# A change to a kernel

A Trainium2 kernel in Tile. Each change is traced through the code before it is run; then its result is given, and at the end why.

## The inputs

From the reference program:

~~~python
D_MODEL = 1024
BATCH = 1
SEQ = 2048
DEPTH = 2
DEC_BATCH = 1
DEC_SEQ = 32
PAST_LEN = 4096
CHUNK = 64
N_A_LAYERS = DEPTH // 2
N_B_LAYERS = DEPTH - N_A_LAYERS
A_HEADS = 8
A_DK = 128
A_DV = 128
A_QK = A_HEADS * A_DK
A_VW = A_HEADS * A_DV
CONV_W = 4
CONV_DIM = 2 * A_QK + A_VW
A_IN = CONV_DIM + A_VW + 2 * A_HEADS
B_Q_HEADS = 16
B_KV_HEADS = 4
B_GROUP = B_Q_HEADS // B_KV_HEADS
B_HD = 64
B_QW = B_Q_HEADS * B_HD
B_KVW = B_KV_HEADS * B_HD
B_IN = 2 * B_QW
WINDOW = 128
WINDOW_CHUNKS = WINDOW // CHUNK
ROPE_DIMS = B_HD // 4
ROPE_THETA = 500000.0
DN_ALPHA = (2 * DEPTH) ** 0.25
DN_BETA = (8 * DEPTH) ** -0.25
LN_EPS = 1e-5
RMS_EPS = 1e-6
kernel_name = 'yoco_gdn_swa_sink_stream_step'
_drawn_inputs = setup_inputs
def setup_inputs(seed: int = 0) -> dict:
    key = jax.random.key(seed)
    ks = jax.random.split(key, 24)
    def nrm(k, shape, scale):
        return jax.random.normal(k, shape, jnp.float32) * scale
    cache_rows = min(WINDOW, PAST_LEN)
    dt = jnp.exp(jax.random.uniform(ks[9], (N_A_LAYERS, A_HEADS), jnp.float32,
                                    minval=math.log(1e-3), maxval=math.log(1e-1)))
    return {
        'x_prompt': nrm(ks[0], (BATCH, SEQ, D_MODEL), 1.0),
        'x_sample': nrm(ks[1], (DEC_BATCH, DEC_SEQ, D_MODEL), 1.0),
        'state_delta': nrm(ks[2], (N_A_LAYERS, DEC_BATCH, A_HEADS, A_DK, A_DV), A_DK ** -0.5),
        'state_conv': nrm(ks[3], (N_A_LAYERS, DEC_BATCH, CONV_W - 1, CONV_DIM), 1.0),
        'cache_k': nrm(ks[4], (DEC_BATCH, cache_rows, B_KV_HEADS, B_HD), 1.0),
        'cache_v': nrm(ks[5], (DEC_BATCH, cache_rows, B_KV_HEADS, B_HD), 1.0),
        'a_w_in': nrm(ks[6], (N_A_LAYERS, D_MODEL, A_IN), D_MODEL ** -0.5),
        'a_conv_w': nrm(ks[7], (N_A_LAYERS, CONV_W, CONV_DIM), CONV_W ** -0.5),
        'a_log': jnp.log(jax.random.uniform(ks[8], (N_A_LAYERS, A_HEADS), jnp.float32, minval=1.0, maxval=16.0)),
        'a_dt_bias': dt + jnp.log(-jnp.expm1(-dt)),
        'a_norm_w': 1.0 + nrm(ks[10], (N_A_LAYERS, A_DV), 0.02),
        'a_w_out': nrm(ks[11], (N_A_LAYERS, A_VW, D_MODEL), (A_VW ** -0.5) * DN_BETA),
        'a_ln_g': 1.0 + nrm(ks[12], (N_A_LAYERS, D_MODEL), 0.02),
        'a_ln_b': nrm(ks[13], (N_A_LAYERS, D_MODEL), 0.02),
        'b_w_kv': nrm(ks[14], (D_MODEL, 2 * B_KVW), D_MODEL ** -0.5),
        'b_w_in': nrm(ks[15], (N_B_LAYERS, D_MODEL, B_IN), D_MODEL ** -0.5),
        'b_sinks': nrm(ks[16], (N_B_LAYERS, B_Q_HEADS), 0.5),
        'b_w_out': nrm(ks[17], (N_B_LAYERS, B_QW, D_MODEL), (B_QW ** -0.5) * DN_BETA),
        'b_ln_g': 1.0 + nrm(ks[18], (N_B_LAYERS, D_MODEL), 0.02),
        'b_ln_b': nrm(ks[19], (N_B_LAYERS, D_MODEL), 0.02),
    }
def setup_inputs(seed=0):
    import zlib
    import numpy as np
    out = dict(_drawn_inputs(seed))
    spreads = {}
    factors = {'a_norm_w': 8.0,
     'a_ln_g': 2.879,
     'a_ln_b': 2.677,
     'b_sinks': 64.0,
     'b_ln_g': 8.416,
     'b_ln_b': 8.252}
    for name, (base, spread) in spreads.items():
        noise = np.random.default_rng([zlib.crc32(name.encode()), seed]).standard_normal(out[name].shape)
        drawn = base * np.exp(spread * noise) if base else spread * noise
        out[name] = __import__('jax').numpy.asarray(drawn.astype(out[name].dtype))
    for name, factor in factors.items():
        out[name] = (out[name] * factor).astype(out[name].dtype)
    return out
~~~

## The kernel

This version passes the check below. Parts that the changes do not touch are left out, as marked.

~~~python
import itertools
import math
from contextlib import ExitStack
import numpy as np
import concourse.bass as bass
import concourse.tile as tile
from concourse import mybir
F32 = mybir.dt.float32
F32R = mybir.dt.float32r
I32 = mybir.dt.int32
AF = mybir.ActivationFunctionType
ALU = mybir.AluOpType
# ... lines 13 to 16 left out
NP = 2048
NS = 32
NT = NP + NS
TB = 416
NB = NT // TB
KC = D // 128
H = 8
# ... lines 24 to 27 left out
NTT = 17
def new_pool(tc, es, name, bufs=1, space=None, side=None):
# ... lines 30 to 35 left out
def fetch_weights(nc, pool, src, queue=None):
    raw = pool.tile([128, KC, 128], F32, tag="w_raw", name="w_raw", bufs=1)
    (queue or nc.sync).dma_start(raw[:], src)
    return raw
def split_fetched(nc, pool, raw, sub):
    hi = pool.tile([128, KC, 128], F32R, tag="w_hi", name="w_hi")
    lo = pool.tile([128, KC, 128], F32R, tag="w_lo", name="w_lo")
    nc.scalar.copy(hi[:], raw[:])
    sub.tensor_tensor(out=lo[:], in0=raw[:], in1=hi[:], op=ALU.subtract)
    return hi, lo
def split_weights(nc, pool, src, sub):
    return split_fetched(nc, pool, fetch_weights(nc, pool, src), sub)
def split_acts(nc, res, b, raws, sub):
    h = res.tile([128, KC, TB], F32R, tag=f"act_hi{b}", name=f"act_hi{b}")
    l = res.tile([128, KC, TB], F32R, tag=f"act_lo{b}", name=f"act_lo{b}")
    for s, raw in raws:
        nc.scalar.copy(h[:, s, :], raw)
        sub.tensor_tensor(out=l[:, s, :], in0=raw, in1=h[:, s, :], op=ALU.subtract)
    return h, l
def project(nc, ps, w, x):
    (hi, lo), (xh, xl) = w, x
    for k in range(KC):
        nc.tensor.matmul(ps, hi[:, k, :], xh[:, k, :], start=(k == 0), stop=False)
        nc.tensor.matmul(ps, hi[:, k, :], xl[:, k, :], start=False, stop=False)
        nc.tensor.matmul(ps, lo[:, k, :], xh[:, k, :], start=False, stop=(k == KC - 1))
        if k % 2 == 1:
            yield 1.13
UNITS = [("v", 0), ("k", 0)] + [(c, j) for j in range(4) for c in "qz"]
SLOTS = ("P1", "P2", "P3", "P4", "P5", "P6", "P7", "P8")
SOURCES = {"v": "w_v", "k": "w_k", "q": "b_w_q", "z": "b_w_z"}
def presplit(nc, pool, I, T):
    V = nc.vector
    def put(src, dst):
        hl = pool.tile([128, 2, 256], F32R, tag="pre_hl", name="pre_hl", bufs=4)
        nc.scalar.copy(hl[:, 0], src)
        V.tensor_tensor(out=hl[:, 1], in0=src, in1=hl[:, 0], op=ALU.subtract)
        nc.sync.dma_start(dst, hl[:].bitcast(F32))
    def outer(i, name, k):
        raw = pool.tile([128, 4, 256], F32, tag="pre_raw", name="pre_raw")
        nc.sync.dma_start(raw[:], I[name][k].rearrange("p (s c) -> p s c", s=4))
        for q in range(4):
            put(raw[:, q], T["wo"][i, k, :, :, q * 256:q * 256 + 256])
            yield
    def unit(n, m):
        kind, j = UNITS[n]
        raw = pool.tile([128, 2, 2, 256], F32, tag="pre_raw", name="pre_raw")
        for c in range(2):
            w = I[SOURCES[kind]][2 * j + c].rearrange("p (h m k) c -> p h m (k c)", h=2, m=2)
            nc.sync.dma_start(raw[:, c], w[:, :, m, :])
        a11, a12, a21, a22 = (raw[:, c, h] for c in range(2) for h in range(2))
        s1, s2 = (pool.tile([128, 256], F32, tag="pre_" + t, name=t) for t in ("s1", "s2"))
        def sum(out, a, b, op):
            V.tensor_tensor(out=out, in0=a, in1=b, op=op)
        def to(slot, src):
            put(src, T["w2"][n, SLOTS.index(slot), :, :, m * 256:m * 256 + 256])
        sum(s1[:], a21, a22, ALU.add)
        to("P1", a11)
        yield
        to("P2", a12)
        yield
        to("P8", a21)
        yield
        to("P4", a22)
        yield
        sum(a21, a11, a21, ALU.subtract)
        to("P5", s1[:])
        yield
        sum(s2[:], s1[:], a11, ALU.subtract)
        to("P7", a21)
        yield
        sum(a12, a12, s2[:], ALU.subtract)
        to("P6", s2[:])
        yield
        to("P3", a12)
        yield
    for k in range(KC):
        yield from outer(0, "a_w_out", k)
    for n in range(len(UNITS)):
        for m in range(2):
            yield from unit(n, m)
    for k in range(KC):
        yield from outer(1, "b_w_out", k)
def block_parts(b):
    lo, hi = b * TB, (b + 1) * TB
    if hi <= NP:
        return [(0, TB, lo)]
    return [(0, NP - lo, lo), (NP - lo, TB, NP)]
def drain(gen):
    for _ in gen:
# ... lines 125 to 131 stand in the diff
        self.ppl = new_pool(tc, left, "p1_psl", 2, PSUM, side="left")
        self.resr = new_pool(tc, right, "p1_resr", 1, side="right")
        self.big = new_pool(tc, mid, "p1_big", 2, side="right")
        self.one = one = new_pool(tc, mid, "p1_one", 1, side="right")
        self.ppr = new_pool(tc, right, "p1_psr", 4, PSUM, side="right")
        self.pt = new_pool(tc, mid, "p1_pt", 2, PSUM, side="right")
        self.turn = 0
        self.convw = one.tile([128, 24, 4], F32, tag="convw", name="convw")
        self.convs = one.tile([128, 24, 3], F32, tag="convs", name="convs")
        self.convo = one.tile([128, 24, 6], F32, tag="convo", name="convo")
        self.sel = one.tile([128, 4, 128], F32, tag="sel", name="sel")
        self.nwh = self.resl.tile([128, 1], F32, tag="nwh", name="nwh")
        raw = one.tile([128, KC, 16], F32, tag="th", name="wab_raw")
        wab = one.tile([128, KC, 32], F32, tag="parts", name="wab")
        nc.scalar.dma_start(raw[:], I["w_ab"])
        nc.gpsimd.memset(wab[:, :, 16:32], 0.0)
        nc.vector.tensor_copy(wab[:, :, 0:16], raw[:])
        self.fold = one.tile([128, 16], F32, tag="fold", name="fold")
# ... lines 150 to 180 stand in the diff
    def qkv(self):
        nc, I, T, G, big, one = self.nc, self.I, self.T, self.G, self.big, self.one
        G["triu"] = one.tile([128, 128], F32, tag="triu", name="triu")
        nc.sync.dma_start(G["triu"][:], I["triu"])
        G["ones"] = one.tile([128, 128], F32, tag="ones", name="ones")
        nc.gpsimd.memset(G["ones"][:], 1.0)
        gtmp = one.tile([128, 8, NTT, H], F32, tag="gtmp", name="gtmp")
        G["cc"] = gtmp[:, 3]
# ... lines 189 to 206 stand in the diff
        for i in range(24):
            kind, h = i // 8, i % 8
            if i < 2:
                R = Rs[i]
            else:
                w = split_weights(nc, self.wp, I["w_in"][i], nc.gpsimd)
                R = self.row(i)
                if i == 23:
                    gate = self.split_gate(nc.gpsimd)
                    first = next(gate)
                for b in range(NB):
                    self.block(R, w, b)
                if i == 23:
                    next(gate)
                    self.gate = itertools.chain([first, None], gate)
            due += 224 / 20 if i >= 4 else 0
            while due >= 1 or i == 23:
                due -= 1
                if next(early, self) is self:
                    break
            nc.gpsimd.tensor_copy(self.convo[:, i, 0:3], R[:, NP:NP + 3])
            nc.gpsimd.tensor_copy(self.convo[:, i, 3:6], R[:, NT + 3:NT + 6])
            y = ys[i] if i < 2 else big.tile([128, NT + 3], F32, tag="y", name="y")
            self.conv(y, R, i, 3 * TB if i < 2 else 0, NT + 3)
            th = one.tile([128, NT + 3], F32, tag="th", name="th")
            nc.scalar.activation(th[:], y[:], AF.Tanh, scale=0.5)
            nc.vector.scalar_tensor_tensor(out=y[:], in0=th[:], scalar=1.0, in1=y[:], op0=ALU.add, op1=ALU.mult)
            dst = T["qkv"[kind]]
            nc.sync.dma_start(dst[0:NTT - 1, :, h, :].rearrange("t p k -> p t k"),
                              y[:, 0:NP].rearrange("p (t k) -> p t k", k=128))
            nc.scalar.dma_start(dst[NTT - 1, :, h, 0:NS], y[:, NP + 3:NP + 3 + NS])
            if kind == 2:
                continue
            nc.scalar.activation(th[:, 0:NP], y[:, 0:NP], AF.Square)
            nc.scalar.activation(th[:, NP:NT], y[:, NP + 3:NP + 3 + NS], AF.Square)
            nc.vector.transpose(R[:, 0:NT], th[:, 0:NT])
            nc.vector.tensor_reduce(out=parts[:, h, :], in_=R[:, 0:NT].rearrange("p (c j) -> p c j", j=32),
                                    axis=AX.X, op=ALU.add)
            if h == 7:
                norms(nc, G, parts, self.sel, kind, one, self.pt)
        nc.sync.dma_start(self.O["conv"][:, :, :], self.convo[:])
    def conv(self, y, R, i, a, z):
        self.nc.scalar.activation(y[:, a:z], R[:, a:z], AF.Copy, scale=self.convw[:, i, 0:1])
        for j in range(1, 4):
            self.nc.vector.scalar_tensor_tensor(out=y[:, a:z], in0=R[:, a + j:z + j], scalar=self.convw[:, i, j:j + 1],
                                                in1=y[:, a:z], op0=ALU.mult, op1=ALU.add)
    def row(self, i):
        R = self.big.tile([128, NT + 6], F32, tag="R", name="R")
        self.nc.gpsimd.memset(R[:, 0:3], 0.0)
        self.nc.gpsimd.tensor_copy(R[:, NP + 3:NP + 6], self.convs[:, i, :])
        return R
    def block(self, R, w, b):
        ps = self.ps()
        drain(project(self.nc, ps[:, :TB], w, self.x[b]))
        for (a, z, tok) in block_parts(b):
            off = tok + 3 if tok < NP else tok + 6
            self.nc.scalar.copy(R[:, off:off + z - a], ps[:, a:z])
    def z(self, blocks, heads, pool, tags, ps, weights, lag=False):
        nc = self.nc
        late = None
        for h in heads:
            w = next(weights)
            for b in blocks:
                p = ps()
                yield from project(nc, p[:, :TB], w, self.x[b])
                th = pool.tile([128, TB], F32, tag=tags[0], name="zth")
                z = pool.tile([128, TB], F32, tag=tags[1], name="z")
                nc.scalar.activation(th[:], p[:, :TB], AF.Tanh, scale=0.5)
                if late:
                    nc.scalar.dma_start(*late)
                nc.vector.tensor_scalar(out=z[:], in0=p[:, :TB], scalar1=self.nwh[:, 0:1], scalar2=None, op0=ALU.mult)
                nc.vector.scalar_tensor_tensor(out=z[:], in0=th[:], scalar=1.0, in1=z[:], op0=ALU.add, op1=ALU.mult)
                store = self.T["z"][h, :, b * TB:(b + 1) * TB], z[:]
                if lag:
                    late = store
                else:
                    nc.sync.dma_start(*store)
                if b == blocks[0]:
                    next(weights)
        if late:
            nc.scalar.dma_start(*late)
    def split_gate(self, sub):
        def fetch(h):
            return fetch_weights(self.nc, self.wp, self.I["w_in"][24 + h])
        w = split_fetched(self.nc, self.wp, fetch(0), sub)
        raw = fetch(1)
        for h in range(8):
            yield w
            if h < 7:
                for t, d in zip(w, self.T["wz"][h]):
                    self.nc.sync.dma_start(d, t[:].rearrange("p k c -> p (k c)").bitcast(F32))
                w = split_fetched(self.nc, self.wp, raw, sub)
                raw = fetch(h + 2) if h < 6 else None
            else:
                self.last, self.next = w, self.kept(0)
            yield
    def kept(self, h):
        w = [self.wp.tile([128, KC, 128], F32R, tag=t, name=t) for t in ("w_hi", "w_lo")]
        for t, d, q in zip(w, self.T["wz"][h], (self.nc.sync, self.nc.scalar)):
            q.dma_start(t[:].rearrange("p k c -> p (k c)").bitcast(F32), d)
        return w
    def kept_gate(self):
        yield
        yield self.last
        yield
        w = self.next
        for h in range(7):
            ahead = self.kept(h + 1) if h < 6 else None
            yield w
            yield
            w = ahead
    def left_ps(self):
        return self.ppl.tile([128, 512], F32, tag="ps", name="ps")
def gates(nc, I, T, G, abT, gtmp, one, pt):
    V = nc.vector
    def bcast(ap):
        return ap.unsqueeze(1).to_broadcast([128, NTT, H])
    al = one.tile([128, H], F32, tag="g_al", name="g_al")
    nc.scalar.dma_start(al[:], I["a_log"].partition_broadcast(128))
    dtb = one.tile([128, H], F32, tag="g_dt", name="g_dt")
    nc.scalar.dma_start(dtb[:], I["dt_bias"].partition_broadcast(128))
    nc.scalar.activation(al[:], al[:], AF.Exp)
    x, e, s, r, w, gc = (gtmp[:, i] for i in range(2, 8))
    V.tensor_tensor(out=x, in0=abT[:, :, 0:8], in1=bcast(dtb), op=ALU.add)
    V.scalar_tensor_tensor(out=e, in0=x, scalar=-1.0, in1=x, op0=ALU.mult, op1=ALU.min)
    nc.scalar.activation(e, e, AF.Exp)
    V.tensor_scalar(out=s, in0=e, scalar1=2.0, scalar2=None, op0=ALU.add)
    V.reciprocal(out=s, in_=s)
    V.tensor_tensor(out=s, in0=s, in1=e, op=ALU.mult)
    V.tensor_tensor(out=w, in0=s, in1=s, op=ALU.mult)
    V.tensor_scalar(out=r, in0=w, scalar1=1.0 / 15.0, scalar2=None, op0=ALU.mult)
    for c in (13, 11, 9, 7, 5, 3):
        V.scalar_tensor_tensor(out=r, in0=r, scalar=1.0 / c, in1=w, op0=ALU.add, op1=ALU.mult)
    V.tensor_scalar(out=r, in0=r, scalar1=1.0, scalar2=2.0, op0=ALU.add, op1=ALU.mult)
    V.tensor_tensor(out=r, in0=r, in1=s, op=ALU.mult)
    V.scalar_tensor_tensor(out=r, in0=x, scalar=0.0, in1=r, op0=ALU.max, op1=ALU.add)
    V.scalar_tensor_tensor(out=r, in0=r, scalar=-1.0, in1=bcast(al), op0=ALU.mult, op1=ALU.mult)
    nc.gpsimd.memset(G["ekd"][:, NTT - 1, :], 0.0)
    nc.scalar.activation(w, abT[:, :, 8:16], AF.Exp, scale=-1.0)
    V.tensor_scalar(out=w, in0=w, scalar1=1.0, scalar2=None, op0=ALU.add)
    V.reciprocal(out=G["cc"], in_=w)
    ps = pt.tile([128, 512], F32, tag="tp", name="g_ps")
    n0 = (NTT - 1) * H
# ... lines 350 to 354 left out
    nc.gpsimd.memset(gc[:, NTT - 1, :], 0.0)
# ... lines 356 to 362 left out
    nc.scalar.activation(G["ekd"][:, 0:NTT - 1, :], gl[:, 0:NTT - 1, :], AF.Exp)
    nc.scalar.activation(G["ekd"][:32, NTT - 1, :], gl[:32, NTT - 1, :], AF.Exp)
    V.tensor_scalar(out=G["ngc"][:], in0=gc, scalar1=-1.0, scalar2=None, op0=ALU.mult)
    for t in range(NTT):
        n = min(128, NT - t * 128)
        tp = pt.tile([128, 512], F32, tag="tp", name="tp")
        nc.tensor.transpose(tp[:H, :n], gc[:n, t, :], G["ident"][:n, :n])
        row = one.tile([H, 128], F32, tag="g_row", name="g_row", bufs=2)
        V.tensor_copy(row[:, :n], tp[:H, :n])
        nc.scalar.dma_start(T["gcum"][t, :, :n], row[:, :n])
# ... lines 373 to 392 left out
def norms(nc, G, parts, sel, kind, one, pt):
    V = nc.vector
    ps = pt.tile([128, 512], F32, tag="tp", name="n_ps")
    pv = ps[:, 0:H * NTT].rearrange("p (h t) -> p h t", h=H)
    for c in range(4):
        m = NTT if c == 0 else NTT - 1
        nc.tensor.matmul(pv[:, :, 0:m], sel[:, c, :], parts[:, :, c::4], start=(c == 0), stop=(c == 3))
    w = H * NTT
# ... lines 401 to 413 left out
def rsqrt_power(nc, G, pool, x, n, w, tag, small=0.0):
# ... lines 415 to 423 left out
class Delta:
    SPLIT = 25
    def __init__(self, tc, es, I, O, T, G):
        self.nc, self.I, self.O, self.T, self.G = tc.nc, I, O, T, G
        nc = tc.nc
        R = "right"
        self.one = one = new_pool(tc, es, "d_one", 1, side=R)
        self.two = new_pool(tc, es, "d_two", 2, side=R)
        self.four = new_pool(tc, es, "d_four", 4, side=R)
        self.sml = new_pool(tc, es, "d_sml", 1, side=R)
        self.keep = self.two
        self.pa = new_pool(tc, es, "d_pa", 2, PSUM, side=R)
        self.pb = new_pool(tc, es, "d_pb", 1, PSUM, side=R)
        self.pc = new_pool(tc, es, "d_pc", 2, PSUM, side=R)
        self.pd = new_pool(tc, es, "d_pd", 1, PSUM, side=R)
# ... lines 439 to 459 left out
    def load(self, ch, name, halves=(0, 1)):
        nc, T, n = self.nc, self.T, ch.n
        ts = slice(ch.t0, ch.t0 + n)
        pool, tag, bufs = (self.sml, "vz", 5) if name in "vz" else (self.four, name, 5 if name == "q" else 4)
        tiles = ch.__dict__.setdefault(name, [])
        for q in halves:
            hs = slice(q * 4, q * 4 + 4)
# ... lines 467 to 472 left out
            tiles.append(t)
    def decays(self, ch):
        nc, V, G = self.nc, self.nc.vector, self.G
        n, ti = ch.n, ch.ti
        ch.E = []
        for q in range(2):
# ... lines 479 to 481 left out
            ch.E.append(E)
# ... lines 483 to 488 left out
    def lower(self, ch):
# ... lines 490 to 493 left out
        for q in range(2):
            hs = slice(q * 4, q * 4 + 4)
# ... lines 496 to 500 left out
        for b in range(n // 32):
            bs = slice(32 * b, 32 * b + 32)
            nc.scalar.copy(nb[bs], ch.npr[bs, :, bs])
        ch.L = self.two.tile([128, 32, 32], F32, tag="L", name="L")
        ch.Tt = self.keep.tile([128, 32, 8], F32, tag="Tt", name="Tt")
        nc.scalar.copy(ch.Tt[:n], self.tinit[:n])
# ... lines 507 to 523 left out
    def turn_k(self, ch):
        nc, G, n = self.nc, self.G, ch.n
        ch.kd = []
        for q in range(2):
# ... lines 528 to 534 left out
            ch.kd.append(kd)
            yield
    def turn_v(self, ch):
        nc, G, n = self.nc, self.G, ch.n
        ch.vn = []
        for q in range(2):
# ... lines 541 to 546 left out
            ch.vn.append(vn)
            yield
    def inside(self, ch):
        nc, V, n = self.nc, self.nc.vector, ch.n
        ch.at = []
        for q in range(2):
            kt, qt, E = ch.k[q], ch.q[q], ch.E[q]
            at = self.four.tile([128, 4, 128], F32, tag="at", name="at")
# ... lines 555 to 558 left out
            ch.at.append(at)
# ... lines 560 to 580 left out
    def invert(self, ch):
# ... lines 582 to 585 left out
        pairs = [(slice(r, r + 32), slice(r + 32, r + 64)) for r in (0, 64)]
# ... lines 587 to 594 left out
        for b in (0, 1):
            bs = slice(32 * b, 32 * b + 32)
            nc.scalar.copy(ta[bs, :, bs], tcf[bs])
# ... lines 598 to 604 left out
        nc.scalar.copy(ta[t0, :, s0], up[t0, :, 0:32])
# ... lines 606 to 612 left out
        low, high = slice(0, 64), slice(64, 128)
# ... lines 614 to 616 left out
        nc.scalar.copy(ta[high, 0:4], y2p[high, 0:4])
        nc.scalar.copy(self.yb[:], y2p[low, 4:8])
        for b in (2, 3, 0, 1):
            bs = slice(32 * b, 32 * b + 32)
            nc.scalar.copy(u[bs, :, bs], ucp[bs])
# ... lines 622 to 637 left out
    def changes(self, ch):
        nc, n = self.nc, ch.n
        ch.vs = []
        for q in range(2):
# ... lines 642 to 645 left out
            nc.scalar.copy(vs[:n], vp[:n])
            ch.vs.append(vs)
            yield
    def seen(self, ch):
# ... lines 650 to 652 left out
        for q in range(2):
            op = self.pd.tile([128, 4, 128], F32, tag="op", name="op")
            for j in range(4):
                nc.tensor.matmul(op[:n, j, :], ch.q[q][:, j, :n], self.S[q][:, j, :], start=(j == 0), stop=False,
                                 skip_group_check=True)
            yield
            for j in range(4):
                nc.tensor.matmul(op[:n, j, :], ch.at[q][:n, j, :n], ch.vs[q][:n, j, :], start=False, stop=(j == 3),
                                 skip_group_check=True)
            o = self.two.tile([128, 4, 128], F32, tag="o", name="o")
            ch.o.append(o)
            nc.scalar.copy(o[:n], op[:n])
            yield
    def advance(self, ch):
        nc, V, G, n = self.nc, self.nc.vector, self.G, ch.n
        sps = []
        for q in range(2):
# ... lines 670 to 672 left out
            sps.append(sp)
# ... lines 674 to 702 left out
        nc, V, T, n = self.nc, self.nc.vector, self.T, ch.n
# ... lines 704 to 711 left out
    def run(self, chunks, S, first, second, side, done):
        V, P = self.nc.vector, self.nc.gpsimd
        none = iter(())
        at = lambda i: chunks[i] if 0 <= i < len(chunks) else None
# ... lines 716 to 754 left out
        for i in range(len(chunks) + 1):
# ... lines 756 to 827 left out
            if i in (11, 12):
                second.step()
# ... lines 830 to 841 left out
    def save(self, name):
        for q in range(2):
            self.nc.sync.dma_start(self.O[name][q * 4:q * 4 + 4].rearrange("h p v -> p h v"), self.S[q][:])
    def sampled(self, pool):
        S = []
        for q in range(2):
            t = pool.tile([128, 4, 128], F32, tag=f"Sp{q}", name="Sp", bufs=1)
            self.nc.sync.dma_start(t[:], self.I["state_delta"][q * 4:q * 4 + 4].rearrange("h p v -> p h v"))
            S.append(t)
        return S
class Ahead(Delta):
    def __init__(self, tc, es, left, I, O, T, G):
        self.nc, self.I, self.O, self.T, self.G = tc.nc, I, O, T, G
# ... lines 855 to 860 left out
    def inverses(self, chunks):
# ... lines 862 to 867 left out
        for i, (ch, tmp) in enumerate(zip(chunks, tmps)):
# ... lines 869 to 894 left out
class OutNorm:
    def __init__(self, tc, es, name, side, I, pre, banks, wo, G):
        self.nc = nc = tc.nc
        self.G = G
# ... lines 899 to 912 left out
    def split(self, got, n):
        nc = self.nc
        g, r = got
        ghi = self.two.tile([128, KC, 128], F32R, tag="g_hi", name="g_hi")
        glo = self.two.tile([128, KC, 128], F32R, tag="g_lo", name="g_lo")
        nc.scalar.copy(ghi[:, :, :n], g[:, :, :n])
        nc.vector.tensor_tensor(out=glo[:, :, :n], in0=g[:, :, :n], in1=ghi[:, :, :n], op=ALU.subtract)
        return ghi, glo, r
    def tile(self, got, n, tail=False):
        nc, V = self.nc, self.nc.vector
        ghi, glo, r = got
        st = self.two.tile([128, 2, 6], F32, tag="st", name="st")
        w = self.w
        for c in range(2):
            cs = slice(c * 512, c * 512 + 512)
            ps = self.pp.tile([128, 512], F32, tag="po", name="po")
            for k in range(KC):
                nc.tensor.matmul(ps[:n], ghi[:, k, :n], w[0][k][:, cs], start=(k == 0), stop=False)
                nc.tensor.matmul(ps[:n], ghi[:, k, :n], w[1][k][:, cs], start=False, stop=False)
                nc.tensor.matmul(ps[:n], glo[:, k, :n], w[0][k][:, cs], start=False, stop=(k == KC - 1))
                if k % 2 == 1:
                    yield 6 * 0.227
            V.scalar_tensor_tensor(out=r[:n, cs], in0=r[:n, cs], scalar=ALPHA, in1=ps[:n], op0=ALU.mult, op1=ALU.add)
            V.bn_stats(out=st[:n, c, :], in_=r[:n, cs])
        mv = self.two.tile([128, 2], F32, tag="mv", name="mv")
        V.bn_aggr(out=mv[:n], in_=st[:n])
        rs = rsqrt_power(nc, self.G, self.two, mv[:n, 1:2], n, 1, "ln", LN_EPS)
        tabs = self.tabs
        if not tail:
            nb = self.two.tile([128, 1], F32, tag="nb", name="nb")
            V.scalar_tensor_tensor(out=nb[:n], in0=mv[:n, 0:1], scalar=-1.0, in1=rs[:n], op0=ALU.mult, op1=ALU.mult)
            nc.scalar.activation(r[:n], r[:n], AF.Identity, bias=nb[:n, 0:1], scale=rs[:n, 0:1])
            nc.gpsimd.tensor_tensor(out=r[:n], in0=r[:n], in1=tabs[0][:n], op=ALU.mult)
            nc.gpsimd.tensor_tensor(out=r[:n], in0=r[:n], in1=tabs[1][:n], op=ALU.add)
        else:
            for c in range(2):
                cs = slice(c * 512, c * 512 + 512)
                V.scalar_tensor_tensor(out=r[:n, cs], in0=r[:n, cs], scalar=mv[:n, 0:1], in1=tabs[0][:n, cs],
                                       op0=ALU.subtract, op1=ALU.mult)
                V.scalar_tensor_tensor(out=r[:n, cs], in0=r[:n, cs], scalar=rs[:n, 0:1], in1=tabs[1][:n, cs],
                                       op0=ALU.mult, op1=ALU.add)
        yield r
class O1:
    def __init__(self, tc, es, I, O, T, G):
        self.nc, self.I, self.T, self.G = tc.nc, I, T, G
        self.on = OutNorm(tc, es, "o1", "left", I, "a", 2, T["wo"][0], G)
        self.steps = 0
        self.bank = None
    def fetch(self, c0, row, n):
        return self.on.fetch(self.T["g"][c0 // 128, :, :, :n], self.I["x"][row:row + n, :], n)
    def turned(self, h, c0, row, n):
        nc, T = self.nc, self.T
        room = None if self.bank is not None else self.on.one.tile([128, KC, 128], F32, tag="g", name="hT")
        for q in range(2):
# ... lines 967 to 972 left out
            (nc.scalar.copy if q == 0 else nc.vector.tensor_copy)(hT[:, :, :n], tr[:, :, :n])
            nc.sync.dma_start(T["hT"][q * 4:q * 4 + 4, :, c0:c0 + n].rearrange("h p t -> p h t"), hT[:, :, :n])
            yield 0.44
    def tiles(self, tiles, ready, more):
        late = extra = iter(())
        got = self.fetch(*tiles[0])
        yield 0.0
        got = self.on.split(got, tiles[0][2])
        yield 0.0
        for i, t in enumerate(tiles):
# ... lines 983 to 987 left out
            for j, out in enumerate(self.on.tile(got, t[2], True)):
# ... lines 989 to 997 left out
            got = ahead
# ... lines 999 to 1002 left out
class P2:
# ... lines 1004 to 1007 left out
    def __init__(self, tc, ring, right, mid, I, O, T, G):
        self.tc, self.nc, self.I, self.O, self.T, self.G = tc, tc.nc, I, O, T, G
        self.wp = new_pool(tc, ring, "p2_w", self.RING, side="right")
# ... lines 1011 to 1029 left out
        self.todo, self.second, self.staged = [], [], []
    def load_right(self):
        nc = self.nc
        self.x0 = [[self.res.tile([128, TB], F32R, tag=f"x{s}{k}", name=f"x0_{s}") for k in range(KC)] for s in "hl"]
        raws = []
        def fetch(k):
            raw = self.wk.tile([128, TB], F32, tag=("ra", "rs")[k % 2], name="act_raw", bufs=4 - k % 2)
            nc.sync.dma_start(raw[:], self.T["hT"][k, :, 0:TB])
            raws.append(raw)
# ... lines 1039 to 1041 left out
        for k in range(KC):
            yield
            nc.scalar.copy(self.x0[0][k][:], raws[k][:])
            nc.gpsimd.tensor_tensor(out=self.x0[1][k][:], in0=raws[k][:], in1=self.x0[0][k][:], op=ALU.subtract)
# ... lines 1046 to 1050 left out
    def queries(self, n):
        if n not in self.ahead:
            nc, T = self.nc, self.T
            if n == "s":
                qs = self.kp.tile([128, 8, NS], F32, tag="qs", name="qs", bufs=2)
                nc.sync.dma_start(qs[:], T["bq"][:, :, NP:NT].rearrange("h p t -> p h t"))
# ... lines 1057 to 1068 left out
    def open_left(self, left):
        self.resl = new_pool(self.tc, left, "p2_resl", 1, side="left")
        self.ppl = new_pool(self.tc, left, "p2_psl", 6, PSUM, side="left")
    def high(self, name, k, src):
        h, l = (self.resl.tile([128, TB], F32R, tag=f"{name}{s}{k}", name="xs_" + s) for s in "hl")
        self.nc.scalar.copy(h[:], src[:])
# ... lines 1075 to 1078 left out
    def fetch(self, ph, k):
        t0 = (2 * ph - 1) * TB
        raw = {}
        for h, b in ((0, 0), (0, 1), (1, 1), (1, 0)):
            raw[h, b] = t = self.stg.tile([128, TB], F32, tag=f"s{h}{b}", name=f"b{h + 1}{b + 1}")
            self.nc.sync.dma_start(t[:], self.T["hT"][4 * h + k, :, t0 + b * TB:t0 + b * TB + TB])
        self.staged.append(raw)
    def load_pair(self, ph):
# ... lines 1087 to 1089 left out
        self.cs = [self.resl.tile([128, 2 * TB], F32, tag=c, name=c) for c in ("cos", "sin")]
# ... lines 1091 to 1124 left out
    def load(self, most=2):
        for _ in range(most):
            if self.loads and len(self.held) < self.RING:
                what, slot = self.loads.pop(0)
                w = self.wp.tile([128, 2, 4, 128], F32R, tag="w", name="w")
                if what is None:
                    flat = w[:].rearrange("p s k c -> p (s k c)")
                    self.nc.sync.dma_start(flat.bitcast(F32), self.T["wo"][1][slot // 2, :, slot % 2])
                    self.out.append(flat)
# ... lines 1134 to 1136 left out
                self.held.append((what, slot, w))
# ... lines 1138 to 1142 left out
        return self.ppr.tile([128, 512], F32, tag="ps", name="ps")
    def spare(self):
        return self.wk.tile([128, 4, 128], F32, tag="rs", name="hT")
    def product(self, ps, w, x, first, last, ks=range(4)):
        nc = self.nc
        for k in ks:
            xh, xl = x[k]
            nc.tensor.matmul(ps, w[:, 0, k], xh[:], start=first and k == 0, stop=False, skip_group_check=True)
            nc.tensor.matmul(ps, w[:, 0, k], xl[:], start=False, stop=False, skip_group_check=True)
            nc.tensor.matmul(ps, w[:, 1, k], xh[:], start=False, stop=last and k == 3, skip_group_check=True)
    def units(self, units):
        self.loads = [(u, s) for u in units for s in self.slots(u)] + [(None, i) for i in range(self.RING)]
        self.held, self.out = [], []
# ... lines 1156 to 1159 left out
    def after(self, most=2):
        second, self.second = self.second, []
        for f in second:
            then = f()
            if then is not None:
                self.second.append(then)
        for _ in range(most):
            if self.todo:
                then = self.todo.pop(0)()
                if then is not None:
                    self.second.append(then)
    def rest(self):
        while self.todo or self.second:
# ... lines 1173 to 1180 left out
        ps = (self.ppl or self.ppr).tile([128, 512], F32, tag="ps", name="ps")[:, :TB]
# ... lines 1182 to 1197 left out
    def winograd(self, unit):
# ... lines 1199 to 1202 left out
        A, B, C = (self.ppl.tile([128, 512], F32, tag="ps", name="ps")[:, :TB] for _ in range(3))
        def new(tag):
            pool, bufs = (self.wk, 4) if tag == "ra" else (self.resl, 1)
# ... lines 1206 to 1250 left out
    def post(self, kind, i, a, t0, cs, off):
        nc, V, O, T = self.nc, self.nc.vector, self.O, self.T
        ts = slice(t0, t0 + TB)
# ... lines 1254 to 1260 left out
        def turn():
# ... lines 1262 to 1268 left out
            nc.scalar.copy(vt, tr[:, 0:3, :])
            nc.scalar.copy(vb[:TB - 384, 0:128], tr[:TB - 384, 3, :])
            cs = slice(i * 128, i * 128 + 128)
# ... lines 1272 to 1280 left out
        def add(s):
            V.tensor_tensor(out=a[:], in0=a[:], in1=s[:], op=ALU.add)
            nc.sync.dma_start(T["bk" if kind == "k" else "bq"][i, :, ts], a[:])
            if kind == "k" and t0 + TB == NT:
                nc.scalar.dma_start(O["k_last"][i, :, :], a[:, TB - 160:TB])
                nc.scalar.dma_start(O["s_kT"][i, :, 96:128], a[:, TB - NS:TB])
        def wait():
            return turn if t0 else lambda: lambda: turn()
        self.todo.append({"z": gate, "v": wait}.get(kind, rope))
class Attention:
    def __init__(self, tc, left, keep, I, O, T, G):
        self.keep = keep
        self.tc, self.nc, self.I, self.O, self.T, self.G = tc, tc.nc, I, O, T, G
# ... lines 1294 to 1306 left out
        self.pend, self.todo, self.prev = [], [], None
        self.data, self.probs, self.turned = {}, {}, {}
        self.late = False
    def open_right(self, right, pieces):
        nc, tc = self.nc, self.tc
        R = "right"
        self.oone = new_pool(tc, right, "u_one", 1, side=R)
        self.otwo = new_pool(tc, right, "u_two", 2, side=R)
        self.pp = new_pool(tc, right, "u_pp", 1, PSUM, side=R)
        self.ps_t.append(new_pool(tc, right, "u_pt", 1, PSUM, side=R))
# ... lines 1317 to 1326 left out
    def load_v(self, a, z):
        nc, T = self.nc, self.T
        both = T["bv"][a * 64:z * 64, :].rearrange("(c k) d -> k c d", k=128)
        nc.sync.dma_start(self.vp[:, a // 2:z // 2, :], both)
        for h in range(2):
            rows, off = slice(h * 64, h * 64 + 64), slice(64 - h * 64, 128 - h * 64)
# ... lines 1333 to 1341 left out
    def start(self, n):
        nc, T, two = self.nc, self.T, self.two
# ... lines 1344 to 1347 left out
        if n == "s":
            qs = self.qs(n)
            nc.sync.dma_start(zs[:, :, :NS], T["bz"][:, :, NP:NT].rearrange("h p t -> p h t"))
# ... lines 1351 to 1353 left out
            nc.sync.dma_start(self.ks[:, :, 128:160], T["bk"][:, :, NP:NT].rearrange("a p t -> p a t"))
# ... lines 1355 to 1357 left out
            nc.sync.dma_start(self.vn[:], T["bv"][NP:NT, :])
# ... lines 1359 to 1370 left out
        at = 0 if pair is None else (pair * 2 - c0) * 64
        return c0 * 64, nk, pair, at, one, 0 if one is None else (one - c0) * 64
    def scores(self, n):
        nc = self.nc
        qs = self.start(n)[0]
        tiles = []
        for p in range(2):
            S = self.scores_tile()
            if n == "s":
                for half in range(2):
                    hs = slice(half * 64, half * 64 + 64)
                    nc.tensor.matmul(S[:, half, 0, :160], qs[hs, p * 4:p * 4 + 4, :], self.ks[hs, p, :],
                                     start=True, stop=True)
                tiles.append((S[:, :, 0, :160], self.sks[:, p * 2:p * 2 + 2]))
            else:
# ... lines 1386 to 1389 left out
                for u in range(2):
                    for half in range(2):
                        hs = slice(half * 64, half * 64 + 64)
                        nc.tensor.matmul(S[:, half, u, :nk], qs[hs, n % 2, p * 4 + 2 * u:p * 4 + 2 * u + 2, :],
                                         kT[hs, p, k0:k0 + nk], start=True, stop=True)
                tiles.append((S[:, :, :, :nk].rearrange("r h u k -> r (h u) k"), self.nsk[:, p * 4:p * 4 + 4]))
        for p, t in enumerate(tiles):
# ... lines 1397 to 1406 left out
    def exps(self, n, p):
# ... lines 1408 to 1410 left out
        P = thr.tile([128, 4, 192], F32, tag="P", name="P")
# ... lines 1412 to 1417 left out
    def norm(self, n, p):
# ... lines 1419 to 1422 left out
        def scale(out, part, f):
            nc.gpsimd.tensor_tensor(out=out, in0=part, in1=f, op=ALU.mult)
# ... lines 1425 to 1427 left out
        else:
            _, _, pair, at, single, off = self.keys(n)
            if pair is not None:
                part = P[:, :, at:at + 128]
                scale(part, part, sm[:].unsqueeze(2).to_broadcast([128, 4, 128]))
# ... lines 1433 to 1438 left out
    def turn(self, n, p):
        nc, V, thr, ident = self.nc, self.nc.vector, self.thr, self.G["ident"]
        P, single = self.probs.pop((n, p))
        pt = thr.tile([128, 6, 128], F32, tag="pt", name="pt")
        self.turned[n, p] = pt
        if n == "s":
            for half in range(2):
# ... lines 1446 to 1448 left out
                nc.scalar.copy(pt[:, 2 * half, :], tr[:, 0, :])
                V.tensor_copy(pt[:32, 2 * half + 1, :], tr[:32, 1, :])
                yield
            return
        _, _, pair, at, one, _ = self.keys(n)
# ... lines 1454 to 1458 left out
        for copy in (nc.scalar.copy, V.tensor_copy):
            now, src = src[:3], src[3:]
            if now:
                tr = self.turn_tile()
                for i, (_, a) in enumerate(now):
                    nc.tensor.transpose(tr[:, i, :], a, ident[:, :])
                c = now[0][0]
                copy(pt[:, c:c + len(now), :], tr[:, :len(now), :])
            yield
    def values(self, n):
# ... lines 1469 to 1472 left out
        for p in range(2):
            pt = self.turned.pop((n, p))
            if n == "s":
                for half in range(2):
                    gs = slice((p * 2 + half) * 64, (p * 2 + half) * 64 + 64)
                    oo = ot[half * 64:half * 64 + 64, p, 0:128]
                    nc.tensor.matmul(oo, self.vc[:, gs], pt[:, 2 * half, :], start=True, stop=False)
                    nc.tensor.matmul(oo, self.vn[:, gs], pt[:32, 2 * half + 1, :], start=False, stop=True)
                of = ot[:, p, 0:128].rearrange("p (t k) -> p t k", t=4)
                sl = slice(0, NS)
            else:
                _, _, pair, _, one, _ = self.keys(n)
                if pair is not None:
                    for h in range(2):
                        hs = slice(h * 64, h * 64 + 64)
                        nc.tensor.matmul(ot[hs, p], self.vp[:, pair, p * 128 + h * 64:p * 128 + h * 64 + 64],
                                         pt[:, 2 * h:2 * h + 2, :], start=True, stop=one is None)
                if one is not None:
                    for h in range(2):
                        hs = slice(h * 64, h * 64 + 64)
                        nc.tensor.matmul(ot[hs, p], self.vd[:, one, p, hs], pt[:, 4:6, :],
                                         start=pair is None, stop=True)
                of = ot[:, p].rearrange("q (t k) -> q t k", t=4)
                sl = slice((n % 2) * 64, (n % 2) * 64 + 64)
            gated.append((p, of))
        for p, of in gated:
            V.tensor_tensor(out=graw[:, p * 4:p * 4 + 4, sl], in0=of, in1=zs[:, p * 4:p * 4 + 4, sl], op=ALU.mult)
        if n == "s":
            self.pend.append((NP, NS, graw))
        elif n % 2 == 1:
            self.pend.append(((n - 1) * 64, 128, graw))
# ... lines 1504 to 1576 left out
    def rest(self):
# ... lines 1578 to 1580 left out
        for f in self.todo:
            f()
    def ready(self):
# ... lines 1584 to 1588 left out
        nc.scalar.copy(ghi[:, :, :n], graw[:, :, :n])
# ... lines 1590 to 1592 left out
    def outs(self, got):
        while got is not None:
            ahead = None
            last = self.late and not self.pend
            for j in self.finish(*got, last):
                if j == 2:
                    for f in self.todo:
                        f()
                    self.todo = []
# ... lines 1602 to 1604 left out
            got = ahead
    def finish(self, t0, n, r, ghi, glo, tail):
# ... lines 1607 to 1610 left out
        for c in range(2):
            cs = slice(c * 512, c * 512 + 512)
# ... lines 1613 to 1629 left out
        def scale():
# ... lines 1631 to 1635 left out
            nc.sync.dma_start(self.O["y"][t0:t0 + n, :], r[:n])
        if not tail:
            self.todo.append(scale)
        else:
            halves = [slice(c * 512, c * 512 + 512) for c in range(2)]
# ... lines 1641 to 1643 left out
            for cs, queue in zip(halves, (nc.sync, nc.scalar)):
                V.scalar_tensor_tensor(out=r[:n, cs], in0=r[:n, cs], scalar=rs[:n, 0:1], in1=tabs[1][:n, cs],
                                       op0=ALU.mult, op1=ALU.add)
                queue.dma_start(self.O["y"][t0:t0 + n, cs], r[:n, cs])
        yield 7
class Filler:
# ... lines 1650 to 1658 left out
    def step(self):
# ... lines 1660 to 1662 left out
def program(tc, I, O, T, G):
    nc = tc.nc
    left, right, mid = ExitStack(), ExitStack(), ExitStack()
    p1 = P1(tc, left, right, mid, I, O, T, G)
# ... lines 1667 to 1671 left out
    ahead = Ahead(tc, mid, left, I, O, T, G).inverses(chunks[:2])
    ET = mybir.EngineType
    with tc.manual_schedule(engines={ET.PE, ET.DVE, ET.Activation}):
# ... lines 1675 to 1681 left out
    delta = Delta(tc, right, I, O, T, G)
# ... lines 1683 to 1685 left out
    def gated():
        yield from p1.z((3, 4), (7, *range(7)), zp, ("zth", "z"), p1.left_ps, kept)
        left.close()
        o1.append(O1(tc, left, I, O, T, G))
# ... lines 1690 to 1695 left out
    def both(a, b):
        for i, _ in enumerate(a):
            drain(itertools.islice(b, 2 if i < 4 else 1))
        drain(b)
    def outputs():
        tiles = [(t * 128, t * 128, min(128, NT - t * 128)) for t in range(NTT)]
        yield from o1[0].tiles(tiles, lambda t: t[0] in sent, more)
    def more(i):
        if i == 0:
            yield from p2[0].load_right()
            fill.append(p2[0].units(sequence))
# ... lines 1707 to 1722 left out
    with tc.manual_schedule(engines={ET.PE, ET.DVE, ET.Activation}):
# ... lines 1724 to 1726 left out
    p2.append(P2(tc, ring, right, mid, I, O, T, G))
    o1[0].room = p2[0].spare
    o1[0].bank = p2[0].right_ps
    with tc.manual_schedule(engines={ET.PE, ET.DVE, ET.Activation}):
# ... lines 1731 to 1735 left out
    with tc.manual_schedule(engines={ET.PE, ET.DVE, ET.Activation, ET.Pool}):
# ... lines 1737 to 1749 left out
    att = Attention(tc, left, p2.keep, I, O, T, G)
    order = list(range(10, 32)) + ["s"] + list(range(10))
    with tc.manual_schedule(engines={ET.PE, ET.DVE, ET.Activation, ET.SP}):
# ... lines 1753 to 1756 left out
        for i, _ in enumerate(att.opening([order.pop(0) for _ in range(4)], p2.after)):
# ... lines 1758 to 1770 left out
    with tc.manual_schedule(engines={ET.PE, ET.DVE, ET.Activation}):
# ... lines 1772 to 1779 left out
def make_consts(tc, I, pool):
    nc = tc.nc
    G = {}
# ... lines 1783 to 1786 left out
    for name in ("hn", "eq", "ekd", "egl", "ngc"):
        G[name] = pool.tile([128, NTT, H], F32, tag=name, name="t_" + name)
    return G
OUT_SHAPES = {
    "conv": (128, 24, 6),
# ... lines 1792 to 1797 left out
    "y": (NT, D),
}
def host_inputs(inp):
# ... lines 1801 to 1805 left out
    out["xT"] = c(x.reshape(NB, TB, KC, 128).transpose(0, 3, 2, 1))
    w = inp["a_w_in"][0]
    out["w_in"] = c(w[:, :4096].reshape(KC, 128, 32, 128).transpose(2, 1, 0, 3))
# ... lines 1809 to 1838 left out
    cs = np.ones((128, NT), f)
    sn = np.zeros((128, NT), f)
# ... lines 1841 to 1851 left out
SCRATCH = {
    "q": (NTT, 128, 8, 128),
    "k": (NTT, 128, 8, 128),
    "v": (NTT, 128, 8, 128),
    "z": (8, 128, NT),
    "gcum": (NTT, 8, 128),
    "o": (NS, 8, 128),
    "g": (NTT, 128, 8, 128),
    "h": (NT, D),
    "hT": (8, 128, NT),
    "bq": (8, 128, NT),
    "bz": (8, 128, NT),
    "bk": (2, 128, NT),
    "bv": (NT, 256),
}
SPLIT_SCRATCH = {"wz": (8, 2, 128, D), "w2": (10, 8, 128, 2, 512), "wo": (2, KC, 128, 2, D)}
def kernel(**inputs):
# ... lines 1869 to 1872 left out
    arrays, I, O = {}, {}, {}
    for k, a in host.items():
        arrays[f"in_{k}"] = a
        I[k] = nc.dram_tensor(f"in_{k}", a.shape, F32, kind="ExternalInput").ap()
    for k, shape in OUT_SHAPES.items():
        O[k] = nc.dram_tensor(f"out_{k}", shape, F32, kind="ExternalOutput").ap()
    with tile.TileContext(nc, schedule_with_timeline_sim=True) as tc, ExitStack() as es:
        cons = new_pool(tc, es, "cons", side="left")
        dr = new_pool(tc, es, "scratch", 1, DRAM)
        T = {k: dr.tile(list(shape), F32, tag=k, name="s_" + k) for k, shape in SCRATCH.items()}
        T.update({k: dr.tile(list(shape), F32, tag=k, name="s_" + k) for k, shape in SPLIT_SCRATCH.items()})
        G = make_consts(tc, I, cons)
        program(tc, I, O, T, G)
        nc.sync.dma_start(O["s_kT"][:, :, 0:96], I["cache_kT"][:, :, 32:128])
        nc.scalar.dma_start(O["s_v"][0:96, :], I["cache_v"][32:128, :])
        nc.scalar.dma_start(O["s_v"][96:128, :], T["bv"][NP:NT, :])
        nc.sync.dma_start(O["v_last"][:, :], T["bv"][NP - 128:NP, :])
    r = run_bass_kernel_spmd(nc, [arrays], core_ids=[0]).results[0]
    o = {k: np.asarray(r[f"out_{k}"]) for k in OUT_SHAPES}
    conv = o["conv"].transpose(2, 1, 0).reshape(2, 3, 3072)
    kl = o["k_last"][:, :, 0:128].transpose(2, 0, 1).reshape(1, 128, 4, 64)
    sk = o["s_kT"].transpose(2, 0, 1).reshape(1, 128, 4, 64)
    outs = (
# ... lines 1896 to 1898 left out
        conv[0][None, None],
# ... lines 1900 to 1902 left out
        conv[1][None, None],
# ... lines 1904 to 1907 left out
~~~

## The check

Each version is built for the chip and then run in the instruction-level simulator with its race detector on. The run must end, and the outputs must be finite and agree with the reference within bounds. A version can fail by a data race, a semaphore race, a deadlock, NaN or inf, wrong values, a read of memory that it has not written, or a refusal by the build. The simulator fills memory that was never written with NaN and refuses most reads of bytes that still belong to an earlier tile. Tile gives a tile its slot at its first write; tiles of one tag take their slots in the order in which the code first writes them, while other ready work may be reordered; a deadlock over slots is found when the kernel is built. The race detector takes semaphore waits and drains, with what follows from them, as order. Queue order serves between TensorE's matmuls and transposes, except in the row-tile case below; on another engine it does not order a compute instruction's write after an earlier compute instruction's read, whatever the distance. It also counts as data races, when nothing orders them, two engines on one PSUM bank and 32-partition quadrant, reads included; two matmuls from different row tiles of one tiling mode into one bank and quadrant; and two Pool instructions in which different Q7 cores both read or both write the same 16 partitions, the cores being counted from each operand's start partition. A wait on an engine's compute instruction covers its earlier compute instructions. Most reads of SBUF or PSUM bytes last written under another tensor's name are refused, padding included.

## Change 1, to the kernel above

~~~diff
--- before.py
+++ after.py
@@ -125,7 +125,7 @@
         pass
 class P1:
     def __init__(self, tc, left, right, mid, I, O, T, G):
-        self.nc, self.I, self.O, self.T, self.G = tc.nc, I, O, T, G
+        self.tc, self.nc, self.I, self.O, self.T, self.G = tc, tc.nc, I, O, T, G
         nc = tc.nc
         self.resl = new_pool(tc, left, "p1_resl", 1, side="left")
         self.wp = new_pool(tc, left, "p1_w", 2, side="left")
@@ -150,31 +150,36 @@
         nc.vector.tensor_copy(self.fold[:], G["ident"][:, 0:16])
         for j in range(1, 4):
             nc.vector.tensor_tensor(out=self.fold[:], in0=self.fold[:], in1=G["ident"][:, 32 * j:32 * j + 16], op=ALU.add)
+        self.wab = wab
         self.abr = one.tile([128, NT], F32, tag="th", name="abr")
         self.x, self.w0 = [], []
-        for b in range(NB):
-            if b < 2:
-                self.w0.append(split_weights(nc, self.wp, I["w_in"][b], nc.gpsimd))
-            raws = []
-            ps = self.ps()
-            step = 2 if b == 0 else 4
-            for q in range(KC // step):
-                raw = self.big.tile([128, step, TB], F32, tag="Ry"[q % 2], name="act_raw")
-                s = slice(q * step, q * step + step)
-                (nc.sync if q % 2 == 0 else nc.scalar).dma_start(raw[:], I["xT"][b][:, s, :])
-                raws.append((s, raw[:]))
-                for i in range(step):
-                    k = q * step + i
-                    j = k % 4
-                    nc.tensor.matmul(ps[32 * j:32 * j + 32, :TB], wab[:, k, :], raw[:, i, :], start=(k < 4),
-                                     stop=(k >= KC - 4), skip_group_check=True)
-            nc.scalar.copy(self.abr[:, b * TB:(b + 1) * TB], ps[:, :TB])
-            self.x.append(split_acts(nc, self.resr if b < 3 else self.resl, b, raws, nc.vector))
+        self.part(0)
         nc.sync.dma_start(self.convw[:], I["conv_w"])
         nc.sync.dma_start(self.convs[:], I["conv_state"])
         nc.sync.dma_start(self.nwh[:], I["norm_w"])
         nc.scalar.mul(self.nwh[:], self.nwh[:], 0.5)
         nc.scalar.dma_start(self.sel[:], I["sel"])
+    def part(self, b):
+        nc, I = self.nc, self.I
+        if b == 0:
+            self.w0.append(split_weights(nc, self.wp, I["w_in"][0], nc.gpsimd))
+        raws = []
+        ps = self.ps()
+        step = 2 if b == 0 else 4
+        for q in range(KC // step):
+            raw = self.big.tile([128, step, TB], F32, tag="Ry"[q % 2], name="act_raw")
+            s = slice(q * step, q * step + step)
+            (nc.sync if q % 2 == 0 else nc.scalar).dma_start(raw[:], I["xT"][b][:, s, :])
+            raws.append((s, raw[:]))
+            for i in range(step):
+                k = q * step + i
+                j = k % 4
+                nc.tensor.matmul(ps[32 * j:32 * j + 32, :TB], self.wab[:, k, :], raw[:, i, :], start=(k < 4),
+                                 stop=(k >= KC - 4), skip_group_check=True)
+        nc.scalar.copy(self.abr[:, b * TB:(b + 1) * TB], ps[:, :TB])
+        self.x.append(split_acts(nc, self.resr if b < 3 else self.resl, b, raws, nc.vector))
+        if b == 0:
+            self.w0.append(split_weights(nc, self.wp, I["w_in"][1], nc.gpsimd))
     def ps(self):
         self.turn += 1
         return (self.ppl if self.turn % 3 == 0 else self.ppr).tile([128, 512], F32, tag="ps", name="ps")
@@ -189,18 +194,21 @@
         abT = gtmp[:, 0:2].rearrange("p a t h -> p (a t h)").rearrange("p (t c) -> p t c", c=16)
         nc.gpsimd.memset(abT[:, NTT - 1, :], 0.0)
         Rs = [self.row(0), self.row(1)]
-        for b in range(NB):
-            for t in range(b * TB // 128, NTT if b == NB - 1 else (b + 1) * TB // 128):
-                n = min(128, NT - t * 128)
-                tp = self.pt.tile([128, 512], F32, tag="tp", name="tp")
-                nc.tensor.matmul(tp[:n, :16], self.abr[:, t * 128:t * 128 + n], self.fold[:], start=True, stop=True)
-                nc.vector.tensor_copy(abT[:n, t, :], tp[:n, :16])
-            for i in range(2):
-                self.block(Rs[i], self.w0[i], b)
-            if b == 2:
-                ys = [big.tile([128, NT + 3], F32, tag="y", name="y") for i in range(2)]
-                for i in range(2):
-                    self.conv(ys[i], Rs[i], i, 0, 3 * TB)
+        with self.tc.manual_schedule(engines={mybir.EngineType.PE}):
+            for b in range(NB):
+                if b:
+                    self.part(b)
+                self.block(Rs[0], self.w0[0], b)
+                for t in range(b * TB // 128, NTT if b == NB - 1 else (b + 1) * TB // 128):
+                    n = min(128, NT - t * 128)
+                    tp = self.pt.tile([128, 512], F32, tag="tp", name="tp")
+                    nc.tensor.matmul(tp[:n, :16], self.abr[:, t * 128:t * 128 + n], self.fold[:], start=True, stop=True)
+                    nc.vector.tensor_copy(abT[:n, t, :], tp[:n, :16])
+                self.block(Rs[1], self.w0[1], b)
+                if b == 2:
+                    ys = [big.tile([128, NT + 3], F32, tag="y", name="y") for i in range(2)]
+                    for i in range(2):
+                        self.conv(ys[i], Rs[i], i, 0, 3 * TB)
         gates(nc, I, T, G, abT, gtmp, one, self.pt)
         parts = one.tile([128, 8, NT // 32], F32, tag="parts", name="parts")
         early, due = presplit(nc, one, I, T), 0.0
~~~

### Trace

1. Hunks in order.
- `__init__` additionally stores `self.tc`.
- `self.wab = wab` keeps the small projection weights under the same tile (pool `one`, tag "parts"). The five-trip loop in `__init__` becomes a single `self.part(0)`.
- New method `part(b)` has the old body. It takes one PSUM tile (tag "ps"), raw tiles in `self.big` under tags "R" and "y", a strip of `self.abr`, and `act_hi{b}`/`act_lo{b}`. For b = 0 it also splits `w_in[0]` before and `w_in[1]` after.
- In `qkv`, the block loop is put in `manual_schedule` for PE. It calls `self.part(b)` for b = 1..4, then `block` on `Rs[0]`, the abT turns, `block` on `Rs[1]`, and at b = 2 the `ys` and `conv`.

2. Weights. `self.wp` has 2 buffers for "w_hi" and "w_lo" and 1 for "w_raw". Before, `w0[0]` and `w0[1]` were made at b = 0 and 1. Now both are made in `part(0)`. Two tiles fit two slots; "w_raw" is freed after the first split's `nc.scalar.copy` and Pool subtract. The third weight pair is written at i = 2, after all blocks of `w0[0]` in code order, and those blocks do not need it. This closes.

3. Names and indices. Is `self.x[b]` present when `block(Rs[0], self.w0[0], b)` reads it? `part(0)` appends entry 0, and `part(b)` appends entry b just before. For abT, b = 0 turns t = 0..2, reading abr columns 0..383 of the 416 written. b = 1 turns t = 3..5 (384..767 of 832). b = 2 turns t = 6..8 (up to 1151 of 1248). b = 3 turns 9..12 (up to 1663 of 1664). b = 4 turns 13..16, the last with n = 32, ending at 2080. Every column read is written first, under the name `abr`.

4. Tags "th" and "parts" in `one` (1 buffer). "th" holds `wab_raw`, whose last reader is the `tensor_copy` into `wab`, then `abr`. The next "th" tile is the `th` of i = 0, after the loop. `wab` is now read until `part(4)`; the `parts` tile comes after the loop, with its first write at `tensor_reduce` of i = 8. The norm inputs therefore wait for earlier work only. No cycle arises here.

5. PSUM. `ps()` takes every third tile from `ppl` (2 banks) and the rest from `ppr` (4), with `pt` holding 2, so 8 banks in all. Per trip b = 1..4 there are three "ps" tiles: one from `part`, two from `block`. Each is emptied by ScalarE copies after its matmuls. In `part` the four column strips `ps[32 * j:32 * j + 32]` start at partitions 0, 32, 64, 96: distinct quadrants of one bank, each opened by k < 4 and accumulated by k >= 4. The Trainium skill's PSUM page makes the clear of has_written bits per bank and quadrant, so the opening matmul of strip 1 does not clear strip 0. This grouping is sound.

6. Tags "R" and "y" in `self.big`. `self.big = new_pool(tc, mid, "p1_big", 2, side="right")` gives 2 slots per tag. `part(0)` has step = 2, so q = 0..3 and tags R, y, R, y: two "R" tiles, two "y" tiles, fitting the slots. Their readers are the wab matmuls, the ScalarE copy to `act_hi0` and the VectorE subtract to `act_lo0`; all of these are free to run, so those slots are given back.

7. Next in code order, `Rs = [self.row(0), self.row(1)]`. `row` does `R = self.big.tile([128, NT + 6], F32, tag="R", name="R")`, then `self.nc.gpsimd.memset(R[:, 0:3], 0.0)`. That memset is the first write, so each takes an "R" slot: both slots are now in use by Rs[0] and Rs[1]. Which accesses close these tiles? `block` writes to them for b = 0..4, then `conv`, the convo copies, and (for i of kinds 0 and 1) `nc.vector.transpose(R[:, 0:NT], ...)` and the `tensor_reduce` that reads `R[:, 0:NT]`. All of those for Rs[0] come in trip i = 0 of the 24-trip loop, after the b loop.

8. First trip, b = 0: no `part`; `block(Rs[0], self.w0[0], 0)` and `block(Rs[1], self.w0[1], 0)` use `self.x[0]`. Runs through.

9. Second trip, b = 1: `self.part(1)` with step = 4, q = 0, 1. At q = 0, `self.big.tile([128, step, TB], F32, tag="Ry"[q % 2], ...)` has tag "R", and its first write is the `nc.sync.dma_start` from `I["xT"][1]`. It is the third live "R" tile over 2 slots. Could a slot come from an earlier raw? Those of `part(0)` are already the predecessors whose slots Rs[0] and Rs[1] took, because tiles of one tag are first written in code order. So the DMA waits for the release of Rs[0] or Rs[1].

10. Can that release happen? Rs[0]'s release needs `block(Rs[0], self.w0[0], 1)`, whose ScalarE copy reads a PSUM tile made by `project` over `self.x[1]`. `self.x[1]` is written by `split_acts` from `raws`, which includes the raw at q = 0 still waiting for its slot. Rs[1] needs `self.x[1]` through its own `block` likewise. The chain is: raw(b=1,q=0) -> slot of Rs[0]/Rs[1] -> block b = 1 -> x[1] -> raw. This is a closed cycle.

11. Might the two memsets be deferred past the raws, as other ready work may be reordered? Tags fix the order of first writes, so Rs[0], Rs[1] precede the b = 1 raw in tag "R". The cycle does not depend on PE manual order. In the former code all five trips of raws stood in `__init__`, before `row(0)`, so tag "R" had no such wait.

12. Tag "y" has a second case: at b = 2, `ys` takes two "y" slots by `self.conv(ys[i], ...)`, and both stay live through `self.conv(y, R, i, 3 * TB, NT + 3)`. At b = 3, q = 1 asks for a "y" slot, again needed by the blocks that feed those tails. The last trip, b = 4, repeats both. These stand behind the first cycle.

13. The line of `program` that calls `qkv` is left out, so whether the new PE region is nested in another cannot be told; nothing rests on it. No unordered access or unwritten byte was found in the printed lines. The slot cycle of steps 9 and 10 is certain on every schedule and is found while the kernel is built, before any simulated instruction. The forecast is a deadlock over the two "R" slots of `p1_big`.

Verdict before the run: it deadlocks (chance of passing: 3 in 100).

### Result

The version deadlocked.

~~~text
DeadlockException: Deadlock detected!
Tile act_raw_246 (needed by I-247, InstDMACopy from kernel.py::172) is waiting for a slot of tag 'R' of pool 'p1_big' (bufs=2); all of that tag's slots are held by R_176, R_179.
Tile w_raw_901 (needed by I-902, InstDMACopy from kernel.py::38) is waiting for a slot of tag 'w_raw' (without tag= or offset=, a tile's tag is its name) of pool 'p1_w' (bufs=1); all of that tag's slots are held by w_raw_745.
Tile w_hi_747 (needed by I-749, InstTensorCopy from kernel.py::43) is waiting for a slot of tag 'w_hi' (without tag= or offset=, a tile's tag is its name) of pool 'p1_w' (bufs=2); all of that tag's slots are held by w_hi_127, w_hi_161.
If the tiles on a line above must be live at the same time, raise bufs= for their tag or give some of them another tag.
  line 1887, in kernel: with tile.TileContext(nc, schedule_with_timeline_sim=True) as tc, ExitStack() as es:
~~~

## Trying a fix

Steps 9 and 10 found this cycle: act_raw_246, at line 172, is the b = 1 raw; R_176 and R_179 are the two rows. The w_raw_901 and w_hi_747 lines follow from the stalled blocks. Step 12's "y" wait at b = 3 needs mending too.

~~~diff
--- before.py
+++ after.py
@@ -168,5 +168,5 @@
         step = 2 if b == 0 else 4
         for q in range(KC // step):
-            raw = self.big.tile([128, step, TB], F32, tag="Ry"[q % 2], name="act_raw")
+            raw = self.big.tile([128, step, TB], F32, tag="y" if b else "Ry"[q % 2], name="act_raw")
             s = slice(q * step, q * step + step)
             (nc.sync if q % 2 == 0 else nc.scalar).dma_start(raw[:], I["xT"][b][:, s, :])
@@ -206,5 +206,5 @@
                     nc.vector.tensor_copy(abT[:n, t, :], tp[:n, :16])
                 self.block(Rs[1], self.w0[1], b)
-                if b == 2:
+                if b == NB - 1:
                     ys = [big.tile([128, NT + 3], F32, tag="y", name="y") for i in range(2)]
                     for i in range(2):
~~~

Each later part has two raws, which fit the two "y" slots; their readers need neither row's release. The ys tiles now come after part(4), so no raw waits for them, and both conv ranges stay as they were. A raw takes 6656 bytes in a slot that holds a `y` tile of 8332, so no space is added. The remaining risk is a fault in the new PE order or in left-out lines that the deadlock hid. Chance of passing: 86 in 100.

The patched version passed the check.

The pass bears out both waits as mended: it cures the fault, and the loads stay inside the block loop; it was not run on a chip. The early `conv` over the first three blocks no longer stands ahead of parts 3 and 4, and later raws share two slots instead of four, so part b + 1 loads wait for readers of part b. Neither hunk was tested alone.

## Why change 1 failed

The deciding rule comes from the stated slot rule: tiles of one tag take slots in code order of first write, and a slot comes free only after its tile's last use. Before the change, all five `xT` blocks were loaded in `__init__`, ahead of `row(0)` and of `ys`, so no raw tile waited for a tile that needed its data.

On a chip. The build stops while the instructions are being ordered, so no program exists and nothing reaches a chip.

The trace in hindsight. Steps 9 and 10 decided it, and they hold.

Step 4 is false in "its first write at `tensor_reduce` of i = 8": only kind 2 is skipped, so `parts` is first written at i = 0. Step 7 is false in "All of those for Rs[0] come in trip i = 0": the block writes and the first `conv` at b = 2 stand inside the b loop.

Step 12's second cycle, over "y" at b = 3, was masked by the first and never showed in a run. The patched version does not have it, because `ys` follows the last `part`. Step 13 left the enclosing region open; nothing rested on it.

To carry over. When loads are moved behind the first writes of other tiles of their tag, as from before a loop into it, list the tiles of that tag first written ahead of each load, and check that a slot can be freed for it without the data that this load or a later one brings.
